# A change to a kernel

A Trainium2 kernel in raw Bass. Each change is traced through the code before it is run; then its result is given, and at the end why.

## The inputs

From the reference program:

~~~python
D_MODEL = 1024
BATCH = 1
SEQ = 1024
DEPTH = 1
N_BRANCHES = 4
BRANCH_WIDTH = D_MODEL // 4
RMS_EPS = 1e-6
CONV_WIDTH = 4
GLA_HEADS = 4
GLA_DV = BRANCH_WIDTH // GLA_HEADS
GLA_DK = GLA_DV // 2
GLA_RANK = 16
GLA_GATE_NORM = 16.0
GLA_CHUNK = 64
GLA_QK_W = GLA_HEADS * GLA_DK
GLA_V_W = GLA_HEADS * GLA_DV
LRU_WIDTH = BRANCH_WIDTH
LRU_BLOCKS = 4
LRU_C = 8.0
DIFF_HEADS = 4
DIFF_DV = BRANCH_WIDTH // DIFF_HEADS
DIFF_DH = DIFF_DV // 2
DIFF_QK_W = DIFF_HEADS * 2 * DIFF_DH
DIFF_V_W = DIFF_HEADS * DIFF_DV
Q_BLOCK = 128
GDN_HEADS = 4
GDN_DK = BRANCH_WIDTH // GDN_HEADS
GDN_DV = BRANCH_WIDTH // GDN_HEADS
GDN_CHUNK = 64
GDN_QK_W = GDN_HEADS * GDN_DK
GDN_V_W = GDN_HEADS * GDN_DV
IN_SPLITS = (GLA_QK_W, GLA_QK_W, GLA_V_W, GLA_V_W, 2 * GLA_RANK,
             LRU_WIDTH, LRU_WIDTH,
             DIFF_QK_W, DIFF_QK_W, DIFF_V_W,
             2 * GDN_QK_W + GDN_V_W, GDN_V_W, 4 * GDN_HEADS)
D_IN = sum(IN_SPLITS)
MEM_LEN = 256
XATTN_HEADS = 4
TOP_K = 2
~~~

The reference program's inputs, by name, type and shape:

~~~text
x: float32 [1, 1024, 1024]
mem: float32 [1, 256, 1024]
mix_norm: float32 [1, 1024]
w_in: float32 [1, 1024, 3120]
gla_lr_up: float32 [1, 2, 16, 128]
gla_lr_bias: float32 [1, 2, 128]
gla_norm: float32 [1, 64]
lru_conv_w: float32 [1, 4, 256]
lru_conv_b: float32 [1, 256]
lru_w_a: float32 [1, 2, 4, 64, 64]
lru_b_a: float32 [1, 2, 256]
lru_w_x: float32 [1, 2, 4, 64, 64]
lru_b_x: float32 [1, 2, 256]
lru_lambda: float32 [1, 2, 256]
diff_lq1: float32 [1, 32]
diff_lk1: float32 [1, 32]
diff_lq2: float32 [1, 32]
diff_lk2: float32 [1, 32]
diff_norm: float32 [1, 64]
gdn_conv_w: float32 [1, 4, 768]
gdn_a_log: float32 [1, 2, 4]
gdn_dt_bias: float32 [1, 2, 4]
gdn_norm: float32 [1, 64]
merge_w: float32 [1, 4, 1024, 1024]
merge_b: float32 [1, 4, 1024]
branch_up: float32 [1, 4, 256, 1024]
mix_out: float32 [1, 1024, 1024]
xattn_norm: float32 [1, 1024]
mem_norm: float32 [1, 1024]
xattn_wq: float32 [1, 1024, 1024]
xattn_wkv: float32 [1, 1024, 2048]
xattn_wo: float32 [1, 1024, 1024]
moe_norm: float32 [1, 1024]
moe_w_group: float32 [1, 1024, 4]
moe_b_group: float32 [1, 4]
moe_w_expert: float32 [1, 1024, 32]
moe_b_expert: float32 [1, 32]
moe_w1: float32 [1, 32, 1024, 512]
moe_w3: float32 [1, 32, 1024, 512]
moe_w2: float32 [1, 32, 512, 1024]
final_norm: float32 [1024]
~~~

## The kernel

This version passes the check below. Parts that the changes do not touch are left out, as marked.

~~~python
import math
from contextlib import ExitStack
import concourse.bass as bass
from concourse import mybir
P = 128
T = 1024
D = 1024
KT = D // P
TT = T // P
NH = 4
WS = 256.0
GSCALE = 1 / 16
NLAND = 4
EARLY = (2, 3, 4, 5)
LATE = (0, 3)
PAIRS_AT = {(3, 6, 0, 0): [(0, 2)], (3, 6, 0, 1): [(1, 2)], (3, 6, 0, 3): [(2, 2)], (3, 6, 1, 1): [(3, 2)], (3, 6, 1, 3): [(4, 2)],
            (3, 7, 0, 1): [(5, 2)], (3, 7, 0, 3): [(6, 2)], (3, 7, 1, 2): [(7, 0)]}
PSCALE = 16.0
NE = 32
NG = 4
GE = NE // NG
DE = D // 2
KE = DE // P
# ... lines 24 to 29 stand in the diff
U32 = mybir.dt.uint32
ALU = mybir.AluOpType
ACT = mybir.ActivationFunctionType
AX = mybir.AxisListType
EPS = 1e-6
LN_EXP = "natural_log_exp_and_others"
SILU = "silu_and_others"
GQ, GK, GV, GOG, GLR = 0, 128, 256, 512, 768
LX, LG = 800, 1056
DQ, DK, DV = 1312, 1568, 1824
NQKV, NZ, NBA = 2080, 2848, 3104
C_MERGEB = 0
C_LRB = 32
C_LCW = 34
C_LCB = 42
C_LBA = 44
C_LBX = 48
C_LAM = 52
C_GCW = 56
C_MGAIN = 80
NCOLS = 88
R_GLAN, R_DIFFN, R_GDNN = 0, 64, 128
R_ALOG, R_DTB = 192, 200
R_DL = 208
R_BG, R_BE = 336, 340
NROWS = 372
class Counter:
    def __init__(self, sem, name, known):
        self.sem, self.name, self.n, self.known, self.found = sem, name, 0, known, {}
    def mark(self, *key):
        self.n += 1
        assert key not in self.found, (self.name, key)
        self.found[key] = self.n
        return self.sem, 1
    def at(self, *key):
        if self.known is None:
            return self.sem, 1
        return self.sem, self.known[self.name][key]
    def last(self):
        return self.sem, self.n
def plan_panels(A):
    panels = []
    def kview(w):
        return w.rearrange("(k p) n -> p k n", p=P)
    def add(name, parts, groups):
        nk = max(k0 + s.shape[1] for s, k0, c0 in parts)
        panels.append(dict(name=name, parts=parts, nk=nk, groups=groups))
    w_in = kview(A["w_in"])
    def fm(name, c, n=2):
        return [(name, jt, half) for jt in range(n) for half in range(2)]
# ... lines 80 to 134 left out
    at = [0]
# ... lines 136 to 228 left out
    for tt in range(TT):
        late += [("norm_tile", "x1", tt)] + [None] * 3
    late += [None] * (64 + 32 + 18 - late.count(None))
    last = 2 * NH - 1
# ... lines 233 to 245 left out
def build(nc, A, out, known):
# ... lines 247 to 257 left out
    with ExitStack() as ctx:
        def sem(name):
            return ctx.enter_context(nc.semaphore(name))
        def counter(name):
            if name not in counters:
                counters[name] = Counter(sem(name), name, known)
            return counters[name]
# ... lines 265 to 286 left out
        at = [0]
# ... lines 288 to 304 left out
        SG_OFF = take(2048)
        SG = [f32(SG_OFF + 512 * s, 512) for s in range(4)]
        gain_row = f32(SG_OFF, D)
        BR = take(0)
        BR_N = 52992 - BR
        X = f32(BR + 8192, TT, D)
# ... lines 311 to 447 left out
        f_ss, f_r = f32(o + 580, TT), f32(o + 588, TT)
# ... lines 449 to 477 left out
        YG = [f32(H_OFF + 8192 * k, TT, D) for k in range(2)]
        XH_OUT = [YG[0][:, tt, :] for tt in range(TT)]
# ... lines 480 to 565 left out
        gain_in = sem("gain_in")
        GAINS = ["x", "mem", "x1", "x2"]
# ... lines 568 to 612 left out
        def make_hi(e, m, half):
# ... lines 614 to 619 left out
            nc.scalar.activation(half_of(pieces(e, m)[0], half), half_of(XLAND[m], half), ACT.Copy, scale=WS).then_inc(w_hi[m], 1)
# ... lines 621 to 636 left out
        def _(pe):
            for step in schedule:
# ... lines 639 to 986 left out
                elif what in ("x2_tile", "x2_last"):
                    tt = step[1] if what == "x2_tile" else TT
                    v, a, q = counter("vec_norm"), counter("act_norm"), counter("pe_norm")
                    if tt < TT:
# ... lines 991 to 995 left out
                        for k in range(KT):
                            tr = nc.tensor.transpose(PS[:, 2 + 2 * (tt % 2) + k // 4, (k % 4) * P:(k % 4) * P + P],
                                                     X[:, tt, k * P:k * P + P], ident)
# ... lines 999 to 1087 left out
        def _(sp):
            for step in schedule:
                if step[0] == "norm_stats" and step[1] == "x":
                    for tt in (4 * step[2] + 1, 4 * step[2] + 3):
                        sp.dma_start(X[:, tt, :], A["x"][tt * P:tt * P + P, :]).then_inc(x_in[tt], 16)
                    if step[2] == 0:
                        continue
# ... lines 1095 to 1121 left out
                            sp.dma_start(QSTACK[h % 2][to, m, :], DQT[j // 2][rows_of, h // 2, :]).then_inc(stack_in[h], 16)
                elif step[0] == "early_in":
                    sp.wait_ge(*counter("vec_fin").at("done", "gdn"))
                    for s in range(2):
                        sp.wait_ge(gate_out[s], 16 * len(early) // 2)
                    for m, n in enumerate(early):
                        sp.dma_start(early_gate(kind_of[n]), A["early_gates"][m]).then_inc(gate_in, 16)
                elif step[0] == "x_again":
                    tt = step[1]
                    if tt == 0:
                        sp.wait_ge(*counter("pe_fin").at("tr", "gdn", 1))
                        sp.wait_ge(*counter("vec_fin").at("y", 3))
                    sp.dma_start(X[:, tt, :], A["x"][tt * P:tt * P + P, :]).then_inc(x_again, 16)
                elif step[0] == "mem_again":
                    sp.wait_ge(*pe_mm.at(g_of["up", 2, KT - 1, 1]))
                    for tt in range(2):
                        sp.dma_start(MEM[:, tt, :], A["mem"][tt * P:tt * P + P, :]).then_inc(mem_in, 16)
                elif step[0] == "experts_first":
                    sp.wait_ge(*pe_mm.at(g_of["wq", 7, 1]))
                    sp.wait_ge(*counter("vec_merge").at(g_of["up", 3, KT - 1, 1]))
                    sp.dma_start(WR, A["router_w"].rearrange("(k p) n -> p k n", p=P)).then_inc(wr_in, 16)
                    for m in range(3):
                        for half in range(2):
                            sp.dma_start(half_of(XLAND[m], half), half_of(WSRC[m][:, 0], half)).then_inc(w_in[m][half], 16)
                elif step[0] == "x2_rows":
                    for tt in range(4):
                        sp.wait_ge(*counter("vec_norm").at("x2", "xh", tt))
                        sp.dma_start(XH_D[tt * P:tt * P + P, :], XN[tt]).then_inc(xhat_out[tt], 16)
            for tt in range(4, TT):
                sp.wait_ge(*counter("act_norm").at("x2", "xh", tt))
                sp.dma_start(XH_D[tt * P:tt * P + P, :], XN[tt]).then_inc(xhat_out[tt], 16)
            sp.dma_start(gain_row, A["gains"][4].partition_broadcast(P)).then_inc(gain_in, 16)
            def load(e, m, done):
                for half in range(2):
                    sp.wait_ge(w_lo[m], 2 * done - 1 + half)
                    sp.dma_start(half_of(XLAND[m], half).unsqueeze(1), WSRC[m][:, bass.ds(e, 1), half * (KT, KT, KE)[m] // 2:(half + 1) * (KT, KT, KE)[m] // 2])\
                        .then_inc(w_in[m][half], 16)
            def ahead(e, s, n):
                for m in range(2):
                    if not (isinstance(e, int) and e >= NE - 2):
                        load(e + 2, m, e + 2)
                if not (known_to_be(e, 0) or known_to_be(e, NE - 1)):
                    load(e + 1, 2, e + 1)
            def load_beyond(e, j):
                for tt in range(TT):
                    sp.wait_ge(low_in[tt], 16)
                expert = sp.value_load(OVI[0:1, bass.ds(j, 1)], min_val=0, max_val=NE - 1)
                for m in range(3):
                    load(expert, m, e)
            experts(sp, lambda: [load(1, m, 1) for m in range(3)], ahead, lambda: None)
# ... lines 1172 to 1178 stand in the diff
        for i, p in enumerate(panels):
            for k in range(0, p["nk"], 2):
                c = chunk0[i] + k // 2
                n_land[c % NLAND] += 16 * sum(k0 <= k < k0 + s.shape[1] for s, k0, c0 in p["parts"])
                landed[c] = n_land[c % NLAND]
        @block.scalar
        def _(act):
            S = nc.scalar
            for step in schedule:
                what = step[0]
                if what == "conv":
                    i, j = step[1:]
                    c = chunk0[i] + j
                    act.wait_ge(land[c % NLAND], landed[c])
                    if j == 0 and i >= 2:
                        act.wait_ge(*pe_mm.at(last_group[i - 2]))
                    wide = max(c0 + s.shape[2] for s, _, c0 in panels[i]["parts"])
                    S.activation(W[i % 2][0][:, 2 * j:2 * j + 2, 0:wide], LAND[c % NLAND][:, :, 0:wide],
                                 ACT.Copy, scale=WS).then_inc(*act_hi.mark(c))
                elif what == "evac":
                    i, g = step[1:]
                    n = gid[i, g]
                    kind = kind_of[n]
                    name = kind[0]
                    bank = bank_of(n)
                    e = counter("act_evac")
                    if name not in ("mix", "wo"):
                        act.wait_ge(*pe_mm.at(n))
                    if n in kept:
                        if n == kept[0]:
                            act.wait_ge(*counter("vec_gdn").at("state", TT - 1, 1))
                        S.activation(early_gate(kind), bank, ACT.Tanh, scale=0.5 / WS,
                                     bias=half_b[:, 8 * kind[1] + kind[2]:8 * kind[1] + kind[2] + 1]).then_inc(*e.mark(n))
                    elif name == "gate":
                        slot = gate_no[n] % 2
                        if gate_no[n] >= 2 and gates[gate_no[n] - 2] in early:
                            act.wait_ge(gate_out[slot], 16 * sum(m < n and gate_no[m] % 2 == slot for m in early))
                        elif gate_no[n] >= 2:
                            act.wait_ge(*counter("vec_evac").at(up_of(gates[gate_no[n] - 2])))
                        if n == g_of["gate", 1, 0, 0]:
                            act.wait_ge(par_in, 16 * N_PAR)
                            S.activation(half_b, cols[:, C_MERGEB:C_MERGEB + 32], ACT.Copy, scale=0.5).then_inc(*counter("act_bias").mark("half"))
                            act.wait_ge(*counter("act_bias").at("half"))
                        S.activation(SG[gate_no[n] % 2], bank, ACT.Tanh, scale=0.5 / WS,
                                     bias=half_b[:, 8 * kind[1] + kind[2]:8 * kind[1] + kind[2] + 1]).then_inc(*e.mark(n))
                        if n in early:
                            act.wait_ge(*e.at(n))
                            S.dma_start(A["early_gates"][early.index(n)], SG[slot]).then_inc(gate_out[slot], 16)
                    elif name in ("wk", "wv", "wq"):
                        if name == "wk" and g == 0:
# ... lines 1229 to 1238 left out
                        S.activation(dst, src, ACT.Copy, scale=1 / WS).then_inc(*e.mark(n))
                    elif name in ("mix", "wo"):
# ... lines 1241 to 1244 left out
                        for s in range(2):
# ... lines 1246 to 1248 left out
                            S.activation(SQ[:, 0:256], X[:, tt, kind[1] * 256:kind[1] * 256 + 256], ACT.Square,
                                         accum_out=norm_sq[:, tt, kind[1]:kind[1] + 1]).then_inc(*c.mark(name, kind[1], tt))
                    elif name != "up":
# ... lines 1252 to 1282 left out
                        S.activation(dst, src, ACT.Copy, scale=1 / WS).then_inc(*e.mark(n))
                elif what == "x2_tile":
# ... lines 1285 to 1289 left out
                    for b in range(2):
                        S.activation(XT2[tt % 2][0][:, 4 * b:4 * b + 4, :], PS[:, 2 + 2 * (tt % 2) + b, :].rearrange("p (k n) -> p k n", k=4),
                                     ACT.Copy).then_inc(*a.mark("x2", "hi", tt, b))
# ... lines 1293 to 1300 left out
                elif what == "router_prep":
                    act.wait_ge(*counter("vec_norm").at("x1", "xh", TT - 1))
                    S.dma_start(gain_row, A["gains"][GAINS.index("x2")].partition_broadcast(P)).then_inc(gain_in, 16)
                    act.wait_ge(*counter("vec_route").at("router_gain"))
                    S.activation(WRP[0], WR, ACT.Copy, scale=WS).then_inc(*counter("act_route").mark("router_w"))
                elif what == "norm_stats":
                    which, n = step[1:]
                    a = counter("act_norm")
                    if which == "x" and n == 0:
                        S.preload_act_table_set(LN_EXP)
                        for tt in range(0, TT, 2):
                            S.dma_start(X[:, tt, :], A["x"][tt * P:tt * P + P, :]).then_inc(x_in[tt], 16)
                            if tt == 2:
                                S.dma_start(gain_row, A["gains"][0].partition_broadcast(P)).then_inc(gain_in, 16)
                        for tt in (0, 2):
# ... lines 1316 to 1318 left out
                            S.activation(SQ, X[:, tt, :], ACT.Square, accum_out=norm_ss[:, tt:tt + 1]).then_inc(*a.mark(which, "sq", tt))
# ... lines 1320 to 1334 left out
                elif what == "norm_sq" and step[1] % 2 == 0:
# ... lines 1336 to 1339 left out
                    S.activation(SQ, X[:, tt, :], ACT.Square, accum_out=norm_ss[:, tt:tt + 1]).then_inc(*a.mark("x", "sq", tt))
# ... lines 1341 to 1347 left out
                elif what == "norm_tile":
# ... lines 1349 to 1354 left out
                    for b in range(2):
                        S.activation(dst[0][:, 4 * b:4 * b + 4, tt * P:tt * P + P],
                                     PS[:, 2 + 2 * (tt % 2) + b, :].rearrange("p (k n) -> p k n", k=4), ACT.Copy)\
                            .then_inc(*a.mark(which, "hi", tt, b))
                    if which == "mem" and tt == 1:
                        act.wait_ge(*counter("vec_norm").at("mem", "xh", 1))
                        S.dma_start(gain_row, A["gains"][GAINS.index("x1")].partition_broadcast(P)).then_inc(gain_in, 16)
# ... lines 1362 to 1386 left out
                elif what == "lru_fin":
# ... lines 1388 to 1392 left out
                    S.activation(Y[0][0], LHS, ACT.Copy).then_inc(*a.mark("yhi"))
# ... lines 1394 to 1411 left out
                elif what == "gla_kt":
                    d = step[1]
                    a, v, q = counter("act_gla"), counter("vec_gla"), counter("pe_gla")
                    for b in range(2):
# ... lines 1416 to 1418 left out
                        S.activation(KTM[:, 4 * b:4 * b + 4, :], PS[:, 6 + b, :].rearrange("p (c n) -> p c n", c=4), ACT.Copy)\
                            .then_inc(*a.mark("ktm", d, b))
                elif what == "gla_o":
                    d, i = step[1:]
                    if d == 0:
                        act.wait_ge(*counter("pe_gla").at("o", d, i))
                        S.activation(GO[:, i, :], PS[:, 7, 0:256], ACT.Copy).then_inc(*counter("act_gla").mark("o", d, i))
# ... lines 1426 to 1451 left out
                elif what == "fin_tr":
# ... lines 1453 to 1457 left out
                    for ft in range(2):
                        act.wait_ge(*counter("pe_fin").at("tr", br, ft))
                        S.activation(Y[slot][0][:, ft, :], PS[:, 2 + 2 * ft:4 + 2 * ft, :].rearrange("p a b -> p (a b)"),
                                     ACT.Copy).then_inc(*a.mark("yhi", br, ft))
# ... lines 1462 to 1477 left out
                elif what == "diff_tr":
# ... lines 1479 to 1483 left out
                    S.activation(DAT[u % 2][0][:, 4 * r:4 * r + 4, :], PS[:, 6 + r, :].rearrange("p (k n) -> p k n", k=4), ACT.Copy,
                                 scale=PSCALE).then_inc(*a.mark("at", u, r))
                elif what == "diff_pv":
# ... lines 1487 to 1490 left out
                    S.activation(DO[:, qt, h * 64:h * 64 + 64], PS[:, 6, 0:64], ACT.Copy, scale=d_rl[u % 2][:, 0:1])\
# ... lines 1492 to 1516 left out
                elif what == "gdn_tm":
                    s = step[1]
                    a, v, q = counter("act_gdnp"), counter("vec_gdnp"), counter("pe_gdn")
                    if s != "nq":
                        for j in range(4):
                            act.wait_ge(*q.at("tm", s, j))
                            S.activation((NKT if s == "nk" else NVT)[:, 2 * j:2 * j + 2, :],
                                         PS[:, 2 + j, :].rearrange("p (c n) -> p c n", c=2), ACT.Copy).then_inc(*a.mark("tm", s, j))
# ... lines 1525 to 1537 left out
                elif what == "gdn_rows":
                    a = counter("act_gdnp")
                    act.wait_ge(*counter("pe_gdn").at("rows"))
                    S.activation(GROWS[:, 0, :], PS[0:64, 6, 256:384], ACT.Copy).then_inc(*a.mark("rows"))
# ... lines 1542 to 1551 left out
                elif what == "gdn_a":
# ... lines 1553 to 1566 left out
                    elif part == 2:
                        for d in range(2):
                            act.wait_ge(*v.at("lt", i, d))
                            for b in range(4):
                                bp = slice(32 * b, 32 * b + 32)
                                S.activation(GDIAG[i // 4][bp, 16 * d + 4 * (i % 4):16 * d + 4 * (i % 4) + 4, :], NLT[i % 2][d][bp, :, bp], ACT.Copy)\
                                    .then_inc(*a.mark("diag", i, d, b))
                elif what == "gdn_c":
                    i, part = step[1:]
                    a, v, q = (counter(f"{e}_gdn") for e in ("act", "vec", "pe"))
                    for d in range(2):
# ... lines 1578 to 1586 left out
                        elif part in (2, 3):
                            rows_y, cols_y = OFF[d]
                            if part == 2:
                                act.wait_ge(*q.at("y", i, d, 6))
                                S.activation(NY[d][rows_y, :, cols_y], PS[rows_y, 2 + 3 * d, :].rearrange("p (h n) -> p h n", h=NH)[:, :, cols_y],
                                             ACT.Copy, scale=-1.0).then_inc(*a.mark("yn", i, d, 6))
                            else:
                                act.wait_ge(*q.at("zy", i, d, 6))
                                S.activation(NZ_[d][cols_y, :, rows_y], PS[cols_y, 4 + 3 * d, :].rearrange("p (h n) -> p h n", h=NH)[:, :, rows_y],
                                             ACT.Copy).then_inc(*a.mark("z", i, d, 6))
                        elif part == 4:
                            act.wait_ge(*q.at("wk", i, d))
                            S.activation(NWK[d], PS[:, 2 + 3 * d, 0:256].rearrange("p (t n) -> p t n", t=2), ACT.Copy, scale=-1.0)\
                                .then_inc(*a.mark("wk", i, d))
                        elif part == 6 and i < 4:
                            act.wait_ge(*q.at("o", i, d))
                            S.activation(NO[:, c, :], PS[:, 2 + 3 * d, 0:256], ACT.Copy).then_inc(*a.mark("o", i, d))
# ... lines 1604 to 1648 left out
                elif what == "merged_pair":
# ... lines 1650 to 1655 left out
                    S.activation(MP[0][:, k, cs], merged[:, k, cs], ACT.Copy, scale=0.5 / WS).then_inc(*a.mark("merged", k, h))
                    if (k, h) == (KT - 1, 1):
                        act.wait_ge(*counter("vec_evac").at(g_of["up", 3, KT - 1, 1]))
                        S.dma_start(gain_row, A["gains"][1].partition_broadcast(P)).then_inc(gain_in, 16)
# ... lines 1660 to 1673 left out
                elif what == "xattn_t":
                    g = step[1]
                    a, v, q = (counter(f"{e}_xattn") for e in ("act", "vec", "pe"))
                    for m in range(2):
# ... lines 1678 to 1680 left out
                        S.activation(XPT[g % 2][0][:, m, :], PS[:, 4 + m, :], ACT.Copy).then_inc(*a.mark("pt", g, m))
                elif what == "xattn_o":
# ... lines 1683 to 1685 left out
                    for j in range(2):
                        act.wait_ge(*q.at("o", g, j))
                        S.activation(XO[0][:, 2 * h + j, half * 512:half * 512 + 512], PS[:, 6 + j, :], ACT.Copy)\
# ... lines 1689 to 1692 left out
            for tt in range(4, TT):
                act.wait_ge(*counter("vec_norm").at("x2", "gain", tt))
                S.activation(XN[tt], XN[tt], ACT.Copy, scale=norm_r[:, tt:tt + 1]).then_inc(*counter("act_norm").mark("x2", "xh", tt))
# ... lines 1696 to 1709 left out
            def x_copy(e, s):
                for half in range(2):
                    act.wait_ge(pe_xt, 2 * e + 1 + half)
                    S.activation(XT[s][0][:, 4 * half:4 * half + 4, :], PS[:, half, :].rearrange("p (k n) -> p k n", k=4),
                                 ACT.Copy).then_inc(act_xt, 1)
            def y_copy(e, s, n):
                after(act, y_out[s], 16 * n)
                for half in range(2):
                    act.wait_ge(pe_y, 2 * e + 1 + half)
                    S.activation(YB[s][:, half, :], PS[:, 5 + half, :], ACT.Copy, scale=1 / (WS * GSCALE)).then_inc(act_y, 1)
                act.wait_ge(act_y, 2 * e + 2)
                S.dma_start(YROWS[bass.ds(e * P, P), :], YB[s].rearrange("p a b -> p (a b)")).then_inc(y_out[s], 16)
            def g_copy(e):
                act.wait_ge(pe_gt, e + 1)
                S.activation(GUT[0], PS[:, 4, :].rearrange("p (k n) -> p k n", k=KE), ACT.Copy).then_inc(act_gt, 1)
            def period(e, s, n):
                silu(e)
                more = not known_to_be(e, NE - 1)
                if more:
                    make_hi(e + 1, 0, 0)
                    make_hi(e + 1, 0, 1)
                    make_hi(e + 1, 1, 0)
                    x_copy(e + 1, 1 - s)
                    make_hi(e + 1, 1, 1)
                else:
                    make_hi(e, 2, 0)
                    make_hi(e, 2, 1)
                if not known_to_be(e, 0):
                    y_copy(e - 1, 1 - s, n - 1 + s)
                if more and not known_to_be(e, 0):
                    make_hi(e, 2, 0)
                g_copy(e)
                if more and not known_to_be(e, 0):
                    make_hi(e, 2, 1)
            def block_beyond(e, j):
                for m in range(3):
                    make_hi(e, m, 0)
                    make_hi(e, m, 1)
                x_copy(e, 0)
                silu(e)
                g_copy(e)
                y_copy(e, 0, j + NE // 2)
            experts(act, lambda: x_copy(0, 0), period, lambda: y_copy(NE - 1, 1, NE // 2 - 1))
            act.wait_ge(*v.at("gates"))
            beyond_in_line(act, block_beyond)
            a, v = counter("act_final"), counter("vec_final")
            S.preload_act_table_set(LN_EXP)
            for t0, t1 in BATCHES:
                for tt in range(t0, t1):
                    act.wait_ge(*v.at("sum", tt))
                    S.activation(YG[1][:, tt, :], X[:, tt, :], ACT.Square, accum_out=f_ss[:, tt:tt + 1]).then_inc(*a.mark("sq", tt))
                act.wait_ge(*a.last())
# ... lines 1762 to 1767 stand in the diff
            def log1p(x, z, q, s, c, key, half=1.0):
                dve.wait_ge(*c.last())
                V.tensor_scalar(z, x, 2.0, None, ALU.add).then_inc(*c.mark(key, "d"))
                dve.wait_ge(*c.last())
                V.reciprocal(z, z).then_inc(*c.mark(key, "r"))
                dve.wait_ge(*c.last())
                V.tensor_tensor(z, z, x, ALU.mult).then_inc(*c.mark(key, "z"))
                dve.wait_ge(*c.last())
                V.tensor_tensor(q, z, z, ALU.mult).then_inc(*c.mark(key, "q"))
                dve.wait_ge(*c.last())
                V.tensor_scalar(s, q, 1 / 17, None, ALU.mult).then_inc(*c.mark(key, 17))
                for n in (15, 13, 11, 9, 7, 5, 3):
                    dve.wait_ge(*c.last())
                    V.scalar_tensor_tensor(s, s, 1 / n, q, ALU.add, ALU.mult).then_inc(*c.mark(key, n))
                dve.wait_ge(*c.last())
                V.scalar_tensor_tensor(s, s, 1.0, z, ALU.add, ALU.mult).then_inc(*c.mark(key, 1))
                dve.wait_ge(*c.last())
                V.tensor_scalar(s, s, 2.0 / half, None, ALU.mult).then_inc(*c.mark(key, "s"))
                dve.wait_ge(*c.last())
            for step in schedule:
                what = step[0]
                if what == "conv" and step[1] in by_pool:
                    continue
                elif what == "conv":
                    i, j = step[1:]
                    c = chunk0[i] + j
                    wide = max(c0 + s.shape[2] for s, _, c0 in panels[i]["parts"])
                    dve.wait_ge(*act_hi.at(c))
                    V.scalar_tensor_tensor(W[i % 2][1][:, 2 * j:2 * j + 2, 0:wide], LAND[c % NLAND][:, :, 0:wide], WS,
                                           W[i % 2][0][:, 2 * j:2 * j + 2, 0:wide], ALU.mult, ALU.subtract)\
                        .then_inc(*vec_lo.mark(c))
                elif what == "evac":
                    i, g = step[1:]
                    n = gid[i, g]
                    kind = kind_of[n]
                    name = kind[0]
                    bank = bank_of(n)
                    e = counter("vec_evac")
                    if name == "up":
                        first = kind[1] == 1
                        dst = merged[:, kind[2], kind[3] * 512:kind[3] * 512 + 512]
                        gate = early_gate(kind) if gate_of(n) in early + kept else SG[gate_no[gate_of(n)] % 2]
                        if gate_of(n) in early:
                            dve.wait_ge(gate_in, 16 * len(early))
                        else:
                            dve.wait_ge(*counter("act_evac").at(gate_of(n)))
                        dve.wait_ge(*pe_mm.at(n))
                        if not first:
                            dst = SG[2 + add_no[n] % 2]
# ... lines 1817 to 1825 left out
                    elif name in ("mix", "wo"):
# ... lines 1827 to 1829 left out
                        xs = X[:, 2 * kind[2]:2 * kind[2] + 2, kind[1] * 256:kind[1] * 256 + 256]
# ... lines 1831 to 1849 left out
                elif step == ("norm_stats", "x", 0) or what == "norm_sq" and step[1] % 2:
                    v = counter("vec_norm")
                    for tt in (step[1],) if what == "norm_sq" else (1, 3):
# ... lines 1853 to 1855 left out
                        V.tensor_tensor_reduce(out=XSQ, in0=X[:, tt, :], in1=X[:, tt, :], scale=1.0, scalar=0.0, op0=ALU.mult,
# ... lines 1857 to 1867 left out
                elif what == "x2_gain":
# ... lines 1869 to 1871 left out
                    V.tensor_tensor(XN[tt], X[:, tt, :], gain_row, ALU.mult).then_inc(*counter("vec_norm").mark("x2", "gain", tt))
                elif what == "x2_ss":
# ... lines 1874 to 1877 left out
                    V.tensor_reduce(norm_ss[:, 4 * n:4 * n + 4], norm_sq[:, 4 * n:4 * n + 4, :], AX.X, ALU.add)\
                        .then_inc(*counter("vec_norm").mark("x2", "ss", n))
                elif what == "x2_rows":
                    dve.wait_ge(*counter("act_norm").at("x2", 0, "r"))
                    dve.wait_ge(gain_in, 16 * (GAINS.index("x2") + 1))
                    dve.wait_ge(*counter("pe_xattn").at("o", 2 * NH - 1, 1))
                    for tt in range(4):
                        V.scalar_tensor_tensor(XN[tt], X[:, tt, :], norm_r[:, tt:tt + 1], gain_row, ALU.mult, ALU.mult)\
# ... lines 1886 to 1898 left out
                elif what == "norm_stats" and step[1] == "x1":
                    dve.wait_ge(*counter("act_sq").at("mix", 3, TT - 1))
                    dve.wait_ge(*counter("act_norm").at("mem", "ln"))
                    V.tensor_reduce(norm_ss, norm_sq, AX.X, ALU.add).then_inc(*counter("vec_norm").mark(step[1], "ss"))
                elif what == "norm_rows":
                    which = step[1]
                    src = MEM if which == "mem" else X
                    dve.wait_ge(gain_in, 16 * (GAINS.index(which) + 1))
                    dve.wait_ge(*counter("act_norm").at(which, "r"))
                    for row in range(2):
                        V.scalar_tensor_tensor(row_of(which, row), src[:, row, :], norm_r[:, row:row + 1], gain_row, ALU.mult, ALU.mult)\
                            .then_inc(*counter("vec_norm").mark(which, "xh", row))
                elif what == "norm_tile":
                    which, tt = step[1:]
                    v, a = counter("vec_norm"), counter("act_norm")
                    src = MEM if which == "mem" else X
# ... lines 1915 to 1917 left out
                    if which == "x" and tt == 0:
                        dve.wait_ge(gain_in, 16)
# ... lines 1920 to 1923 left out
                    for row in rows_now:
# ... lines 1925 to 1928 left out
                        V.scalar_tensor_tensor(row_of(which, row), src[:, row, :], norm_r[:, row:row + 1], gain_row, ALU.mult, ALU.mult)\
# ... lines 1930 to 1948 left out
                    V.tensor_tensor(l_s, l_s, l_q, ALU.add).then_inc(*v.mark("sp"))
# ... lines 1950 to 2000 left out
                    V.scalar_tensor_tensor(TA, TA, 0.0, TB, ALU.max, ALU.add).then_inc(*v.mark("sp", d))
# ... lines 2002 to 2058 left out
                elif what == "fin":
# ... lines 2060 to 2064 left out
                    V.tensor_reduce(fin_ss, t3, AX.X, ALU.add).then_inc(*v.mark("ss", br))
# ... lines 2066 to 2070 left out
                        V.scalar_tensor_tensor(o3, o3, f["scale"], bc(gain.unsqueeze(1), P, 32, 64), ALU.mult, ALU.mult)\
# ... lines 2072 to 2091 left out
                elif what == "diff_pre":
# ... lines 2093 to 2097 left out
                    V.tensor_reduce(d_lam[:, 0:2], dots, AX.X, ALU.add).then_inc(*v.mark("dots"))
# ... lines 2099 to 2182 left out
                    V.scalar_tensor_tensor(n_t[0], n_t[0], 0.0, n_la, ALU.max, ALU.add).then_inc(*v.mark("sp"))
# ... lines 2184 to 2289 left out
                elif what == "xattn_s":
                    g = step[1]
                    v, a, q = (counter(f"{e}_xattn") for e in ("vec", "act", "pe"))
                    for j in range(2):
# ... lines 2294 to 2296 left out
                        V.tensor_reduce(x_mx[g % 2][:, 2 * j:2 * j + 2], PS[:, 2 + j, :].rearrange("p (a b) -> p a b", a=2), AX.X, ALU.max)\
# ... lines 2298 to 2333 left out
            def first(dst, diff, w, n, key):
                then(V.scalar_tensor_tensor(w, diff, 0.0, bc(K_DESC[:, 32 - n:32].unsqueeze(1), P, TT, n), ALU.is_ge, ALU.mult), *key, "weighted")
                then(V.tensor_reduce(r_wm, w, AX.X, ALU.max), *key, "first")
# ... lines 2337 to 2343 left out
            then(V.tensor_reduce(r_gm, lg, AX.X, ALU.max), "group_max")
            then(V.tensor_tensor(e4, lg, bc(r_gm.unsqueeze(2), P, TT, NG), ALU.subtract), "group_diff0")
            then(V.scalar_tensor_tensor(w4, e4, 0.0, bc(K_DESC[:, 32 - NG:32].unsqueeze(1), P, TT, NG), ALU.is_ge, ALU.mult), "group_diff")
            then(V.tensor_reduce(r_wm, w4, AX.X, ALU.max), "group_first")
# ... lines 2348 to 2352 left out
            then(V.tensor_reduce(r_m1, r_e, AX.X, ALU.max), "max1")
# ... lines 2354 to 2356 left out
            then(V.tensor_reduce(r_m2, r_e, AX.X, ALU.max), "max2")
# ... lines 2358 to 2367 left out
            then(V.tensor_reduce(r_rank, r_pr, AX.X, ALU.add), "rank")
# ... lines 2369 to 2377 left out
            def slots():
# ... lines 2379 to 2392 left out
                then(V.tensor_reduce(slot_list, r_pr, AX.X, ALU.add), "slot")
                then(V.tensor_tensor(t_ge, bc(slot_list.unsqueeze(2), P, 2 * TT, NOV + 1), bc(K_BLK[:, NE:].unsqueeze(1), P, 2 * TT, NOV + 1), ALU.is_ge),
                     "slot_ge")
                then(V.tensor_reduce(t_sum, t_ge[:, :, 0:NOV], AX.X, ALU.add), "slot_block")
                then(V.scalar_tensor_tensor(t_row, t_sum, -float(P), slot_list, ALU.mult, ALU.add), "slot_row")
                then(V.tensor_scalar(t_row, t_row, -float(P * (NE - 1)), None, ALU.add), "slot_row0")
            def gates():
                slots = SLOT.rearrange("p k t -> p (k t)")
                dve.wait_ge(*a.at("top_exp"))
                then(V.tensor_reduce(r_gs, e4, AX.X, ALU.add), "group_sum")
# ... lines 2403 to 2407 left out
                then(V.tensor_reduce(r_ov[:, 0:16], r_cmp, AX.X, ALU.add), "owners")
# ... lines 2409 to 2441 left out
            def x_copy(e, s):
                for half in range(2):
                    dve.wait_ge(act_xt, 2 * e + 1 + half)
                    ks = slice(4 * half, 4 * half + 4)
                    V.tensor_tensor(XT[s][1][:, ks, :], PS[:, half, :].rearrange("p (k n) -> p k n", k=4), XT[s][0][:, ks, :],
                                    ALU.subtract).then_inc(vec_xt, 1)
            def g_copy(e):
                dve.wait_ge(act_gt, e + 1)
                V.tensor_tensor(GUT[1], PS[:, 4, :].rearrange("p (k n) -> p k n", k=KE), GUT[0], ALU.subtract).then_inc(vec_gt, 1)
            def period(e, s, n):
                more = not known_to_be(e, NE - 1)
                if more:
                    make_lo(e + 1, 0, 0)
                    make_lo(e + 1, 0, 1)
                if known_to_be(e, NE - 2):
                    early_slots()
                    gates()
                if known_to_be(e, NE - 1):
                    rows_beyond()
                g_mul(e)
                if more:
                    make_lo(e + 1, 1, 0)
                    x_copy(e + 1, 1 - s)
                    make_lo(e + 1, 1, 1)
                if not known_to_be(e, 0):
                    make_lo(e, 2, 0)
                if not more:
                    make_lo(e, 2, 1)
                g_copy(e)
                if more and not known_to_be(e, 0):
                    make_lo(e, 2, 1)
                if known_to_be(e, 0):
                    slots()
            def first_rows():
                x_copy(0, 0)
            def block_beyond(e, j):
                for m in range(3):
                    make_lo(e, m, 0)
                    make_lo(e, m, 1)
                x_copy(e, 0)
                g_mul(e)
                g_copy(e)
            experts(dve, first_rows, period, index_beyond)
            beyond_in_line(dve, block_beyond)
            v, a = counter("vec_final"), counter("act_final")
            def sums(t0, t1):
                for tt in range(t0, t1):
                    dve.wait_ge(y_in[tt], 16)
                    V.scalar_tensor_tensor(X[:, tt, :], YG[1][:, tt, :], GATE[:, 1, tt:tt + 1], YG[0][:, tt, :], ALU.mult, ALU.add)\
                        .then_inc(*v.mark("sum", tt))
# ... lines 2492 to 2497 stand in the diff
            for tt in range(TT):
                dve.wait_ge(low_in[tt], 16)
                V.scalar_tensor_tensor(YG[0][:, tt, :], YG[0][:, tt, :], GATE[:, 0, tt:tt + 1], X[:, tt, :], ALU.mult, ALU.add)\
                    .then_inc(*v.mark("low", tt))
            dve.wait_ge(*v.last())
            sums(*BATCHES[0])
            for b in range(1, len(BATCHES)):
                sums(*BATCHES[b])
                results(*BATCHES[b - 1])
            results(*BATCHES[-1])
        @block.gpsimd
        def _(pool):
            G = nc.gpsimd
            c = counter("pool_const")
            def select(dst, src, pattern, base, ch, op, fill, key):
                G.affine_select(out=dst, in_=src, compare_op=op, fill=fill, base=base, pattern=pattern, channel_multiplier=ch)\
                    .then_inc(*c.mark(*key))
            G.memset(ident, 0.0).then_inc(*c.mark("ident0"))
            G.memset(ones, 1.0).then_inc(*c.mark("ones"))
            G.memset(eps_col, EPS).then_inc(*c.mark("eps"))
            G.memset(lneighth, math.log(0.125)).then_inc(*c.mark("cols"))
            ZERO_ROW = f32(YP_OFF, D)
            G.memset(ZERO_ROW, 0.0).then_inc(*c.mark("zero_row"))
            pool.wait_ge(*c.last())
            select(ident, ident, [[-1, P]], 0, 1, ALU.not_equal, 1.0, ("ident",))
            select(inc_f, ones, [[1, P]], 0, -1, ALU.is_ge, 0.0, ("inc_f",))
            select(inc_b, ones, [[-1, P]], 0, 1, ALU.is_ge, 0.0, ("inc_b",))
            select(st_f, ones, [[1, P]], 0, -1, ALU.is_gt, 0.0, ("st_f",))
            select(st_b, ones, [[-1, P]], 0, 1, ALU.is_gt, 0.0, ("st_b",))
            G.memset(bd64, 0.0).then_inc(*c.mark("bd0"))
            G.memset(gla_bd, 0.0).then_inc(*c.mark("gbd0"))
            G.memset(LXP[:, :, 0:2], 0.0).then_inc(*c.mark("pad0"))
            G.memset(LXP[:, :, 2 + T:4 + T], 0.0).then_inc(*c.mark("lxpad"))
            pool.wait_ge(*c.last())
            for s in range(2):
                G.memset(bd64[64 * s:64 * s + 64, 64 * s:64 * s + 64], 1.0).then_inc(*c.mark("bd", s))
                pool.wait_ge(*c.last())
            for h in range(NH):
                G.memset(gla_bd[32 * h:32 * h + 32, 64 * h:64 * h + 64], 1.0).then_inc(*c.mark("gbd", h))
                pool.wait_ge(*c.last())
            G.memset(blk_of, 0.0).then_inc(*c.mark("blk0"))
            pool.wait_ge(*c.last())
            for b in range(4):
                G.memset(blk_of[32 * b:32 * b + 32, b:b + 1], 1.0).then_inc(*c.mark("blk", b))
                pool.wait_ge(*c.last())
            for step in schedule:
                what = step[0]
                if what == "conv" and step[1] in by_pool:
                    i, j = step[1:]
                    chunk = chunk0[i] + j
# ... lines 2548 to 2631 left out
                                pool.wait_ge(diag_out[1], 16)
                            k4 = NKT[:, c_, :].rearrange("p (h n) -> p h n", h=NH)
                            G.tensor_tensor(NKE[d].rearrange("p t (u n) -> p (t u) n", u=2), k4, heads(EG[:, 0, d, c_, :]), ALU.mult)\
                                .then_inc(*po.mark("ke", i, d))
                            G.tensor_tensor(NKD[d].rearrange("p t (u n) -> p (t u) n", u=2), k4, heads(EG[:, 1, d, c_, :]), ALU.mult)\
                                .then_inc(*po.mark("kd", i, d))
                elif what == "experts_first":
                    po = counter("pool_route")
                    pool.wait_ge(*counter("vec_merge").at(g_of["up", 3, KT - 1, 1]))
                    for o_, n, b_, ch in ((0, 32, 32, 0), (32, 32, 0, 0), (64, 16, 0, 0)):
                        G.iota(K_INT[:, o_:o_ + n], pattern=[[-1 if b_ else 1, n]], base=b_, channel_multiplier=ch)\
                            .then_inc(*po.mark("iota", o_))
                    G.iota(K_INT[:, 80:88], pattern=[[P, TT]], base=0, channel_multiplier=1).then_inc(*po.mark("iota_tok"))
                    G.iota(K2_INT[:, 0:NBLK + 1], pattern=[[P, NBLK + 1]], base=0, channel_multiplier=0).then_inc(*po.mark("iota_blk"))
                    G.iota(K2_INT[:, NBLK + 1:NBLK + 1 + P], pattern=[[1, P]], base=0, channel_multiplier=0).then_inc(*po.mark("iota"))
            v = counter("vec_route")
            for tt in range(TT):
                pool.wait_ge(xhat_out[tt], 16)
            pool.wait_ge(*v.at("index"))
            for e in range(NE):
                after(pool, pe_xt, 2 * (e - 1))
                G.indirect_dma_start(XR[e % 2], None, XH_D, bass.IndirectOffsetOnAxis(IDX[:, e:e + 1], 0)).then_inc(rows_in[e % 2], 16)
            pool.wait_ge(*v.at("slots_early_int"))
            pool.wait_ge(y_out[1], 16 * (NE // 2 - 1))
            pool.wait_ge(y_out[0], 16 * NE // 2)
            for m in range(2):
                pool.wait_ge(w_lo[m], 2 * NE)
                pool.wait_ge(w_hi[m], 2 * NE)
            for tt in range(TT):
                G.indirect_dma_start(YG[0][:, tt, :], None, YROWS[0:P * (NE - 1), :], bass.IndirectOffsetOnAxis(SLOT_EARLY[:, tt:tt + 1], 0))\
                    .then_inc(low_in[tt], 16)
            pool.wait_ge(*v.at("gates"))
            number = pool.value_load(OVI[0:1, 16:17], min_val=0, max_val=NOV)
            pool.wait_ge(y_out[1], 16 * NE // 2)
            with pool.If(number > 0):
                for j in range(NOV):
                    with pool.If(number > j):
                        G.indirect_dma_start(XR[0], None, XH_D, bass.IndirectOffsetOnAxis(IDX[:, NE + j:NE + j + 1], 0)).then_inc(rows_in[0], 16)
                        pool.wait_ge(y_out[0], 16 * NE // 2 + 16 * (j + 1))
                pool.wait_ge(*counter("vec_final").at("low", TT - 1))
                for tt in range(TT):
                    G.indirect_dma_start(YG[0][:, tt, :], None, YROWS, bass.IndirectOffsetOnAxis(SLOTU[:, tt:tt + 1], 0)).then_inc(low_again, 16)
                pool.wait_ge(low_again, 16 * TT)
                po = counter("pool_final")
                for tt in range(TT):
                    G.tensor_scalar(YG[0][:, tt, :], YG[0][:, tt, :], GATE[:, 0, tt:tt + 1], None, ALU.mult).then_inc(*po.mark("scaled", tt))
                    pool.wait_ge(*po.last())
                    G.tensor_tensor(YG[0][:, tt, :], YG[0][:, tt, :], X[:, tt, :], ALU.add).then_inc(*po.mark("low", tt))
                pool.wait_ge(*po.last())
# ... lines 2681 to 2686 stand in the diff
    cols[:, C_MGAIN:C_MGAIN + KT] = inputs["moe_norm"][0].reshape(KT, P).T
    cols[:, C_MERGEB:C_MERGEB + 32] = inputs["merge_b"][0].reshape(4 * KT, P).T
    cols[:, C_LRB:C_LRB + 2] = inputs["gla_lr_bias"][0].T
    cols[:, C_LCW:C_LCW + 8] = inputs["lru_conv_w"][0].reshape(4, 2, P).transpose(2, 1, 0).reshape(P, 8)
    cols[:, C_LCB:C_LCB + 2] = inputs["lru_conv_b"][0].reshape(2, P).T
    cols[:, C_LBA:C_LBA + 4] = inputs["lru_b_a"][0].reshape(4, P).T
    cols[:, C_LBX:C_LBX + 4] = inputs["lru_b_x"][0].reshape(4, P).T
    cols[:, C_LAM:C_LAM + 4] = inputs["lru_lambda"][0].reshape(4, P).T
    cols[:, C_GCW:C_GCW + 24] = inputs["gdn_conv_w"][0].reshape(4, 6, P).transpose(2, 1, 0).reshape(P, 24)
    rows = np.concatenate([
        inputs["gla_norm"][0], inputs["diff_norm"][0], inputs["gdn_norm"][0], inputs["gdn_a_log"][0].ravel(),
        inputs["gdn_dt_bias"][0].ravel(), inputs["diff_lq1"][0], inputs["diff_lk1"][0], inputs["diff_lq2"][0],
        inputs["diff_lk2"][0], inputs["moe_b_group"][0], inputs["moe_b_expert"][0]])
    lru_w = np.zeros((P, 8, P), np.float32)
    for d in range(2):
        for gate, name in enumerate(("lru_w_a", "lru_w_x")):
            for b in range(4):
                s = slice(64 * (b % 2), 64 * (b % 2) + 64)
                lru_w[s, 4 * d + 2 * gate + b // 2, s] = inputs[name][0, d, b]
    lr_up = np.zeros((32, 256), np.float32)
    for d in range(2):
        lr_up[16 * d:16 * d + 16, P * d:P * d + P] = inputs["gla_lr_up"][0, d]
    router_w = np.concatenate([inputs["moe_w_group"][0], inputs["moe_w_expert"][0]], axis=1)
    gains = np.stack([inputs["mix_norm"][0], inputs["mem_norm"][0], inputs["xattn_norm"][0], inputs["moe_norm"][0], inputs["final_norm"]])
    return {"cols": cols, "rows": rows, "lru_w": lru_w, "lr_up": lr_up, "gains": gains, "router_w": router_w}
def kernel(**inputs):
    import numpy as np
    import concourse.bacc as _bacc
    from concourse.bass_utils import run_bass_kernel_spmd as _run
    inputs = {n: np.asarray(v) for n, v in inputs.items()}
    arrays = pack_small(inputs, np)
    for n in ("x", "mem", "w_in", "merge_w", "branch_up", "mix_out", "xattn_wkv", "xattn_wq", "xattn_wo"):
        arrays[n] = inputs[n][0]
    for n in ("w1", "w3", "w2"):
        arrays[n] = inputs["moe_" + n][0]
    arrays = {f"in_{n}_dram": np.ascontiguousarray(v) for n, v in arrays.items()}
    def program(known):
        nc = _bacc.Bacc("TRN2", target_bir_lowering=False, num_devices=1)
        A = {n[3:-5]: nc.dram_tensor(n, v.shape, mybir.dt.from_np(v.dtype), kind="ExternalInput").ap()
             for n, v in arrays.items()}
        out = nc.dram_tensor("out_0_dram", (1, T, D), F32, kind="ExternalOutput").ap()
        A["gdn_lq"] = nc.dram_tensor("gdn_lq", (TT, P, 2048), F32, kind="Internal").ap()
        A["early_gates"] = nc.dram_tensor("early_gates", (2 * len(EARLY), P, 512), F32, kind="Internal").ap()
        A["gdn_rows"] = nc.dram_tensor("gdn_rows", (2, 64, P), F32, kind="Internal").ap()
        A["gdn_diag"] = nc.dram_tensor("gdn_diag", (2, 32, 4096), F32, kind="Internal").ap()
        A["gdn_inv"] = nc.dram_tensor("gdn_inv", (2, 2, 32, 4096), F32, kind="Internal").ap()
        A["xhat"] = nc.dram_tensor("xhat", (T, D), F32, kind="Internal").ap()
        A["yrows"] = nc.dram_tensor("yrows", (NBLK * P, D), F32, kind="Internal").ap()
        return nc, build(nc, A, out[0], known)
# ... lines 2736 to 2738 left out
~~~

## The check

Each version is built for the chip and then run in the instruction-level simulator with its race detector on. The run must end, and the outputs must be finite and agree with the reference within bounds. A version can fail by a data race, a semaphore race, a deadlock, NaN or inf, wrong values, a read of memory that it has not written, or a refusal by the build. The simulator fills memory that was never written with NaN and refuses most reads of bytes that still belong to an earlier tile. The race detector takes semaphore waits and drains, with what follows from them, as order. Queue order serves between TensorE's matmuls and transposes, except in the row-tile case below; on another engine it does not order a compute instruction's write after an earlier compute instruction's read, whatever the distance. It also counts as data races, when nothing orders them, two engines on one PSUM bank and 32-partition quadrant, reads included; two matmuls from different row tiles of one tiling mode into one bank and quadrant; and two Pool instructions in which different Q7 cores both read or both write the same 16 partitions, the cores being counted from each operand's start partition. A wait on an engine's compute instruction covers its earlier compute instructions. Most reads of SBUF or PSUM bytes last written under another tensor's name are refused, padding included.

## Change 1, to the kernel above

~~~diff
--- before.py
+++ after.py
@@ -24,6 +24,7 @@
 NOV = (2 * T - 1) // P
 NBLK = NE + NOV
 BATCHES = ((0, 3), (3, 6), (6, 8))
+BY_POOL = (3, 4)
 F32 = mybir.dt.float32
 F16 = mybir.dt.float16
 I32 = mybir.dt.int32
@@ -1172,7 +1173,7 @@
             sp.wait_ge(*counter("vec_route").at("gates"))
             beyond(sp, load_beyond)
             for tt in range(TT):
-                sp.wait_ge(*counter("vec_final").at("out", tt))
+                sp.wait_ge(*counter("pool_out" if tt in BY_POOL else "vec_final").at("out", tt))
                 sp.dma_start(out[tt * P:tt * P + P, :], XH_OUT[tt]).then_inc(out_done, 16)
             sp.wait_ge(out_done, 16 * TT)
         landed, n_land = {}, [0] * NLAND
@@ -1762,6 +1763,10 @@
                 S.activation(f_r[:, t0:t1], f_ss[:, t0:t1], ACT.Ln, scale=1 / D, bias=eps_col).then_inc(*a.mark("ln", t0))
                 act.wait_ge(*a.last())
                 S.activation(f_r[:, t0:t1], f_r[:, t0:t1], ACT.Exp, scale=-0.5).then_inc(*a.mark("r", t0))
+                if t0 == 3:
+                    act.wait_ge(*a.last())
+                    for tt in BY_POOL:
+                        S.activation(XH_OUT[tt], X[:, tt, :], ACT.Copy, scale=f_r[:, tt:tt + 1]).then_inc(*a.mark("scaled", tt))
         @block.vector
         def _(dve):
             V = nc.vector
@@ -2492,6 +2497,8 @@
             def results(t0, t1):
                 dve.wait_ge(*a.at("r", t0))
                 for tt in range(t0, t1):
+                    if tt in BY_POOL:
+                        continue
                     V.scalar_tensor_tensor(XH_OUT[tt], X[:, tt, :], f_r[:, tt:tt + 1], gain_row, ALU.mult, ALU.mult)\
                         .then_inc(*v.mark("out", tt))
             dve.wait_ge(gain_in, 16 * (len(GAINS) + 1))
@@ -2681,6 +2688,10 @@
             for tt in range(TT):
                 G.indirect_dma_start(YG[1][:, tt, :], None, YROWS, bass.IndirectOffsetOnAxis(SLOTU[:, TT + tt:TT + tt + 1], 0))\
                     .then_inc(y_in[tt], 16)
+            pool.wait_ge(gain_in, 16 * (len(GAINS) + 1))
+            for tt in BY_POOL:
+                pool.wait_ge(*counter("act_final").at("scaled", tt))
+                G.tensor_tensor(XH_OUT[tt], XH_OUT[tt], gain_row, ALU.mult).then_inc(*counter("pool_out").mark("out", tt))
     return {n: k.found for n, k in counters.items()}
 def pack_small(inputs, np):
     cols = np.zeros((P, NCOLS), np.float32)
~~~

### Trace

1. The hunks, in order.
 - Constants: `BY_POOL = (3, 4)`, inside `BATCHES[1] = (3, 6)`.
 - SP tail: the wait before the store of `out` rows 3 and 4 moves from `vec_final` to a new counter `pool_out`.
 - ACT tail: when `t0 == 3`, one wait on its own counter, then two Copies `X[:, tt, :]` to `XH_OUT[tt]`, scaled by `f_r[:, tt:tt + 1]`, marked `scaled` on `act_final`.
 - DVE `results`: skips tiles 3 and 4.
 - Pool tail: a wait on `gain_in` for 80, then per tile a wait on `scaled` and an in-place multiply of `XH_OUT[tt]` by `gain_row`, marked on `pool_out`.

2. Constants. Tile 3 and tile 4 are both in batch (3, 6), so `t0 == 3` is met exactly once, at the second trip of the ACT loop. Tile 5 stays with DVE. Every tile 0..7 has exactly one final writer: DVE for 0, 1, 2, 5, 6, 7 and Pool for 3, 4.

3. Counter numbering. Does `counter("pool_out").at("out", 3)` resolve, given that SP asks before Pool marks? `at` returns `(sem, 1)` while `known is None`, and in the other build it looks up `known["pool_out"][("out", 3)]`. Pool marks ("out", 3) = 1 and ("out", 4) = 2, and `build` returns `found` of every counter. The key exists. `act_final` is renumbered by two marks after ("r", 3), and its `at` users read the new numbers: by hand sq 0,1,2 = 1..3, ln 0 = 4, r 0 = 5, sq 3,4,5 = 6..8, ln = 9, r 3 = 10, scaled 3 = 11, scaled 4 = 12, sq 6,7 = 13, 14, ln = 15, r 6 = 16, if the elided lines mark nothing else. No duplicate key arises: `scaled` is new on `act_final` and `out` is the only key on `pool_out`. One semaphore is added; the printed names do not allow a full total against the 256 the Trainium skill gives per core.

4. SP tail. SP's waits run tile 0, 1, 2 on `vec_final`, 3 and 4 on `pool_out` at 1 and 2, then 5, 6, 7 on `vec_final`. Only Pool raises `pool_out`, and it issues 3 before 4, so the value 1 can come only from tile 3. A wait for 2 covers both. The store reads `XH_OUT[3]` after Pool's completion.

5. ACT, the scale operand. Is `f_r[:, 3:4]` complete when the Copy reads it? `a.mark("r", t0)` is the latest mark and `act.wait_ge(*a.last())` follows it, so the wait is for 10 in step 3's numbering, the Exp itself. That matters because same-engine order gives no data visibility for a pointer scalar; here the wait closes it. The next batch writes `f_r[:, 6:8]`, separate columns.

6. ACT, the tensor input. `X[:, 3, :]` is written by DVE in `sums(3, 6)` under ("sum", 3), and ACT has executed `act.wait_ge(*v.at("sum", tt))` for 3, 4, 5 before its Square. After that no printed line writes X tile 3: `sums(6, 8)` writes tiles 6 and 7 only. `results` formerly read it and now skips it.

7. ACT, the output. `XH_OUT[3]` is `YG[0][:, 3, :]`. Could ACT overwrite them before DVE has read them? DVE's last read is `in1` of the sum, `YG[0][:, tt, :]`, and ("sum", 3) is what ACT waited on. That is the write-after-read. The earlier writers through `YG[0]` are the `low_in` gather, the DVE `low` multiply, and on the overflow path the second gather and Pool's `scaled`/`low` pair. DVE waits `low_in[tt]` before its low step and `v.last()` before sums. For the overflow path, Pool runs `pool.wait_ge(*po.last())` before it issues the YG[1] gathers, and DVE's sum waits `y_in[tt]` of those gathers. So all of them precede ("sum", 3), on either branch.

8. ACT operand legality. Copy with a [P, 1] scale pointer, fp32 SBUF to SBUF, is a form ScalarE takes; the Trainium skill's page on activation LUTs lists per-partition pointer operands for scale and has copy as filler in every table set, so LN_EXP serves. The batch (6, 8) Squares write `YG[1]` tiles 6 and 7, disjoint from the new outputs.

9. DVE `results`. With the skip, `results(3, 6)` does `dve.wait_ge(*a.at("r", 3))` and tile 5 alone. Does dropping two marks strand a wait? Printed waits on `vec_final` "out" are only SP's, now for six tiles, all marked. DVE also had nothing waiting on its own tile 3 or 4 output. DVE's concurrent accesses are `YG[0]` tiles 6, 7 in sums and 5 in results; none meets tiles 3 and 4.

10. Pool, `gain_row`. Is 80 reached only by the final gain? The raises of `gain_in` are: ACT at norm_stats x, ACT at `merged_pair` (gains[1]), ACT at `mem` (x1), ACT at `router_prep` (x2), SP with gains[4]. Five times 16 is 80, so the wait for `16 * (len(GAINS) + 1)` needs every one full. DVE uses the same value. `gain_row` is read under the name it was written, and DVE only reads it at the same time.

11. Pool, the product. It waits ("scaled", 3), then reads and writes the same bytes elementwise. Operands are fp32 in SBUF, legal on Pool, no PSUM. Tiles 3 and 4 differ in columns; every operand starts at partition 0, so core k handles partitions 16k..16k+15 in both instructions and no different cores meet on one group. Is the second dependent on the first? No, its input comes from ACT. On the overflow path the earlier Pool writes to these bytes were waited by `po.last()`.

12. Cycle test. Pool waits on ACT; ACT waits on DVE sums; those wait on `y_in`, whose gathers Pool issued just above the new lines. SP raises the last `gain_in` before its experts loop. ACT waits on nothing from `pool_out`. The chain ends without a return edge, and the DVE, ACT and Pool tails all precede SP's store wait.

13. Values. (X·r)·gain is what the DVE form computed, with one extra fp32 store between; the difference is none or rounding. Nothing divides or exceeds ranges.

14. Weighing. No step left a fault. The riskiest access is ACT's overwrite of `YG[0]` tile 3, shared with gathers, DVE and the overflow path; `act.wait_ge(*v.at("sum", tt))` closes it. What remains open is only what rests on elided text, such as the place of `f_r` and the semaphore count. The forecast is that the check passes.

Verdict before the run: it passes the check (chance of passing: 91 in 100).

### Result

The version passed the check. It also gave the right result on a Trainium2 chip.

## Why change 1 passed

A near version deadlocked:

~~~text
DeadlockException: Deadlock detected!
simulate(): machine quiescent with 5 timeline(s) still parked — deadlock:
  The program has branches, so an instruction said to be still to come may never run.
  Core 0: SP is stuck at I-11978 (DMACopy, kernel.py:1177): pool_final (Sem231) is 2 and must be >= 17. PL I-19744 (TensorScalarPtr, kernel.py:2684) would have added 1, but PL has gone past it and it hasn't run.
  Core 0: DVE is stuck at I-19810 (EventSemaphore, just after kernel.py:2502): barrier_Pool_Activation_PE_DVE_SP_release (Sem97) is 0 and must be >= 1. PL I-19815 (EventSemaphore) would add 4, but comes 1 instruction after I-19814, where PL is stuck.
[cut]
~~~

From that version to this one:

~~~diff
--- before.py
+++ after.py
@@ -1174,5 +1174,5 @@
             beyond(sp, load_beyond)
             for tt in range(TT):
-                sp.wait_ge(*counter("pool_final" if tt in BY_POOL else "vec_final").at("out", tt))
+                sp.wait_ge(*counter("pool_out" if tt in BY_POOL else "vec_final").at("out", tt))
                 sp.dma_start(out[tt * P:tt * P + P, :], XH_OUT[tt]).then_inc(out_done, 16)
             sp.wait_ge(out_done, 16 * TT)
@@ -2692,5 +2692,5 @@
             for tt in BY_POOL:
                 pool.wait_ge(*counter("act_final").at("scaled", tt))
-                G.tensor_tensor(XH_OUT[tt], XH_OUT[tt], gain_row, ALU.mult).then_inc(*counter("pool_final").mark("out", tt))
+                G.tensor_tensor(XH_OUT[tt], XH_OUT[tt], gain_row, ALU.mult).then_inc(*counter("pool_out").mark("out", tt))
     return {n: k.found for n, k in counters.items()}
 def pack_small(inputs, np):
~~~

The easiest place to break was the count that SP waits for before it stores tile 3. Pool already marks `pool_final` under `with pool.If(number > 0):`. There the loop over eight tiles marks `scaled` and `low`, 16 marks in all. A `Counter` numbers marks as the code is traced, whether or not a branch runs, so on `pool_final` the key `("out", 3)` becomes 17 and `("out", 4)` becomes 18.

The near version did this. Its message says `pool_final (Sem231) is 2 and must be >= 17`: the two new multiplies ran, the 16 branch marks did not, and the `TensorScalarPtr` named is the `scaled` multiply inside the branch that Pool "has gone past". SP stayed at its `DMACopy`; DVE stood at the end barrier behind it.

Here `.then_inc(*counter("pool_out").mark("out", tt))` uses a counter marked only in the loop over `BY_POOL`, outside the `If`. SP waits for 1 and 2 on either path. The rule comes from the printed `Counter.mark` and `If`, and the message bears it out. The near version with the branch taken is not run.

The data side holds too: ACT overwrites `XH_OUT[3]` only after its wait for `("sum", 3)`, and Pool multiplies after `("scaled", tt)`.

The trace in hindsight. The forecast was right, but only half of its reason was reached. Steps 3 and 4 give `pool_out` the counts 1 and 2 with a single raiser, which is what keeps SP moving. No step says that these marks must stand outside `pool.If(number > 0)`, or that sharing `pool_final` would have made the wait 17; step 12 tests for cycles only.

Step 9 is false in "DVE's concurrent accesses are `YG[0]` tiles 6, 7 in sums and 5 in results": `results(0, 3)` can also write tiles 0 to 2 then, and `results(6, 8)` writes 6 and 7. None is tile 3 or 4, so its finding stands.

The result settles the open doubts of step 14: the semaphore count and `f_r`'s allocation, which rested on left-out lines.

To carry over. When a change adds a mark that another engine waits for, check whether the same counter is also marked inside a runtime `If`: the trace-time number includes those marks, the semaphore does not when the branch is skipped.
